# A change to a kernel

A Trainium2 kernel in raw Bass. Each change is traced through the code before it is run; then its result is given, and at the end why.

## The inputs

From the reference program:

~~~python
D_MODEL = 1024
BATCH = 1
SEQ = 256
DEPTH = 2
ROPE_THETA = 10000.0
MLA_HEADS = 8
MLA_NOPE_DIM = 64
MLA_ROPE_DIM = 32
MLA_V_DIM = 64
MLA_Q_RANK = 768
MLA_KV_RANK = 256
Q_BLOCK = 128
NSA_HEADS = 8
NSA_GROUPS = 2
NSA_HEADS_PER_GROUP = NSA_HEADS // NSA_GROUPS
NSA_HEAD_DIM = 64
CMP_BLOCK = 32
CMP_STRIDE = 16
CMP_HIDDEN = 2 * NSA_HEAD_DIM
SEL_BLOCK = 64
SEL_TOPN = 16
WINDOW = 512
NSA_Q_CHUNK = 64
FORCE_SCORE = 1e9
PEER_HEADS = 8
PEER_KEY_DIM = 128
PEER_N_KEYS = 128
PEER_N_EXPERTS = PEER_N_KEYS * PEER_N_KEYS
PEER_TOPK = 16
PEER_TOKEN_CHUNK = 128
DEEPNORM_ALPHA = (2 * DEPTH) ** 0.25
DEEPNORM_BETA = (8 * DEPTH) ** -0.25
LN_EPS = 1e-5
RMS_EPS = 1e-6
NEG_BIG = -1e30
MLA_MIX = MLA_HEADS * MLA_V_DIM
NSA_MIX = NSA_HEADS * NSA_HEAD_DIM
IN_WIDTHS = (MLA_Q_RANK, MLA_KV_RANK, MLA_ROPE_DIM, NSA_MIX,
             6 * NSA_GROUPS * NSA_HEAD_DIM, 3 * NSA_HEADS, 2 * D_MODEL)
IN_WIDTH = sum(IN_WIDTHS)
kernel_name = "hybrid_mla_nsa_peer_deepnorm"
~~~

The reference program's inputs, by name, type and shape:

~~~text
x: float32 [1, 256, 1024]
positions: int32 [1, 256]
ln_in_g: float32 [1024]
ln_in_b: float32 [1024]
w_in: float32 [2, 1024, 4408]
mla_q_norm: float32 [2, 768]
mla_w_uq: float32 [2, 768, 768]
mla_kv_norm: float32 [2, 256]
mla_w_ukv: float32 [2, 256, 1024]
nsa_cmp_k_pe: float32 [2, 32, 64]
nsa_cmp_k_w1: float32 [2, 2048, 128]
nsa_cmp_k_w2: float32 [2, 128, 64]
nsa_cmp_v_pe: float32 [2, 32, 64]
nsa_cmp_v_w1: float32 [2, 2048, 128]
nsa_cmp_v_w2: float32 [2, 128, 64]
w_branch_mla: float32 [2, 512, 1024]
w_branch_nsa: float32 [2, 512, 1024]
w_out: float32 [2, 1024, 1024]
ln1_g: float32 [2, 1024]
ln1_b: float32 [2, 1024]
peer_w_query: float32 [2, 1024, 1024]
peer_sub_keys: float32 [2, 8, 2, 128, 64]
peer_u: float32 [2, 16384, 1024]
peer_v: float32 [2, 16384, 1024]
ln2_g: float32 [2, 1024]
ln2_b: float32 [2, 1024]
~~~

## The kernel

This version passes the check below. Parts that the changes do not touch are left out, as marked.

~~~python
from contextlib import ExitStack
import numpy as np
import concourse.bass as bass
from concourse import mybir
F32 = mybir.dt.float32
F32R = mybir.dt.float32r
I32 = mybir.dt.int32
U32 = mybir.dt.uint32
BF16 = mybir.dt.bfloat16
ALU = mybir.AluOpType
ACT = mybir.ActivationFunctionType
AX = mybir.AxisListType
P = 128
SEQ, D, DEPTH = 256, 1024, 2
TT = SEQ // P
DK = D // P
HEADS = 8
NOPE, ROPE, VDIM = 64, 32, 64
QKD = NOPE + ROPE
Q_RANK, KV_RANK = 768, 256
HD = 64
# ... lines 22 to 24 left out
NKEYS, TOPK = 128, 16
# ... lines 26 to 41 left out
ROT = HEADS + 3 * GROUPS
COLS_B = [(C_KV + GW, GW), (C_KV + 3 * GW, GW), (C_KR, ROPE), (C_NG, 3 * HEADS)]
WB = 2 * GW + ROPE + 3 * HEADS
SLOTS = 4
# ... lines 46 to 58 left out
T_U = FRONT
T_V = T_U + NKEYS
NT = T_V + NKEYS
TURNS = NT // SLOTS
AHEAD = 3
assert NT % SLOTS == 0 and FRONT % SLOTS == 0
A_LAT, A_RMS, A_B, A_HID, A_KCVC, A_CS, A_ATT, A_BR, A_PQ, A_SCR, A_U, A_G = (
    0, 8, 12, 17, 19, 20, 24, 43, 50, 58, 62, 190)
ATT_ORDER = "F0 F1 O0 F2 O1 F3 O2 F4 -- F5 O3 F6 -- F7 O4 O5 O6 M0 O7".split()
O_STEPS = [2 if k in (2, 3) else 1 for k in range(8)]
# ... lines 69 to 78 stand in the diff
NTR = 46
W_A, W_UQ, W_UKV, W_OUT, W_V = range(5)
NWIDE = 5
R_LAT, R_LN1, R_LN2 = TT, TT + 1, 2 * TT + 1
OPEN = 1
UNITS = [("mla", 0), ("mla", 1), ("sel", 0), ("win", 0), ("sel", 1), ("win", 1)]
NU = len(UNITS) * TT
O_OF = [0, 1, 2, 2, 3, 3]
def unit(u):
    tt, i = divmod(u, len(UNITS))
    kind, hg = UNITS[i]
    tr = [X_AT + u] if tt == 0 else [X_AT + 6 + 2 * (u - 6), X_AT + 7 + 2 * (u - 6)]
# ... lines 91 to 94 left out
EARLY_TURNS = 24
# ... lines 96 to 101 left out
def nth_split(n):
    first = n // SLOTS * SLOTS
# ... lines 104 to 106 left out
FIRST = First(0)
# ... lines 108 to 111 left out
class Steps:
    def __init__(self, eng, sem, base, per_pass, apart=None):
        self.eng, self.sem, self.base, self.per_pass, self.n = eng, sem, base, per_pass, 0
        self.apart = apart
    def link(self, ins):
        ins.then_inc(self.sem, 1)
        self.n += 1
        self.eng.wait_ge(self.sem, self.base + self.n)
        if self.apart is not None:
            self.eng.sem_inc(self.apart, 1)
    def mark(self, ins):
        ins.then_inc(self.sem, 1)
        self.n += 1
    def settle(self):
        self.eng.wait_ge(self.sem, self.base + self.n)
        if self.apart is not None:
            self.eng.sem_inc(self.apart, 1)
    def end(self):
        assert self.n == self.per_pass, (self.n, self.per_pass)
def build(nc, t, out):
    with ExitStack() as ctx:
        def sem(name):
            return ctx.enter_context(nc.semaphore(name))
        base = 16512
        def at(name, shape, dt, offset):
            return nc.alloc_sbuf_tensor_at(name, shape, dt, offset=base + offset)
        K = 1024
        big = at("big", [P, NKEYS // JB, SEQ // TB, JB, TB], F32, 0)
# ... lines 140 to 148 left out
        qT = at("qT", [P, HEADS, SEQ], F32, 32 * K)
        kT = at("kT", [P, HEADS, SEQ], F32, 40 * K)
        ln_par = at("ln_par", [P, 2, D], F32, 40 * K)
        own_raw = at("own_raw", [P, 1024], F32, 32 * K)
        own_lo = at("own_lo", [P, 1024], F32R, 32 * K)
# ... lines 154 to 159 stand in the diff
        v_win = at("v_win", [P, TT, GW], F32, 55 * K)
        v_sel = at("v_sel", [P, TT, GW], F32, 56 * K)
# ... lines 162 to 189 left out
        where = [o]
        def small(name, shape, dt=F32):
            size = int(np.prod(shape[1:])) * (2 if dt == BF16 else 4)
            got = at(name, shape, dt, where[0])
            where[0] += (size + 31) // 32 * 32
            assert base + where[0] <= 229344
            return got
        ident = small("ident", [P, P])
        iota = small("iota", [P, P])
# ... lines 199 to 208 left out
        neg_half = small("neg_half", [P, 4])
        picks = small("picks", [P, 3, TT, P])
# ... lines 211 to 224 stand in the diff
        r_pos = small("r_pos", [P, TOPK], U32)
        r_ab = small("r_ab", [P, 2, TOPK], U32)
        r_abf = small("r_abf", [P, 2, TOPK])
        first_i = at("first_i", [P, 4, P], F32, where[0])
# ... lines 229 to 233 left out
        gsum = small("gsum", [P, TT * HEADS])
# ... lines 235 to 252 left out
        pos_f = small("pos_f", [P, TT])
# ... lines 254 to 259 stand in the diff
        loaded = [sem(f"loaded{s}") for s in range(SLOTS)]
# ... lines 261 to 265 left out
        acc_read = [sem("acc_read0"), sem("acc_read1")]
# ... lines 267 to 309 left out
        best_ready = sem("best_ready")
        quarter_read = sem("quarter_read")
        gate_exp = sem("gate_exp")
# ... lines 313 to 317 left out
        whole_ready = sem("whole_ready")
# ... lines 319 to 324 left out
        route_step = sem("route_step")
        ln_step = sem("ln_step")
# ... lines 327 to 332 stand in the diff
        def _(sp):
            for free in slot_free:
                sp.sem_inc(free, OPEN)
            for tt in range(TT):
# ... lines 337 to 348 stand in the diff
                sp.dma_start(raw[:, s], src).then_inc(loaded[s], 16)
            def load_part(l, n, width):
                s = n % SLOTS
                sp.wait_ge(slot_free[s], OPEN + l * TURNS + n // SLOTS)
                sp.dma_start(raw[:, s, :width], t["front"][l, n, :, :width]).then_inc(loaded[s], 16)
            def load_past_own(l, first):
                for n in range(first, first + SLOTS):
                    if n == first + SLOTS - 1:
                        sp.wait_ge(slot_free[SLOTS - 1], OPEN + l * TURNS + n // SLOTS)
                        sp.sem_inc(loaded[SLOTS - 1], 16)
                    load_tile(l, n, t["front"][l, n])
            for l in range(DEPTH):
# ... lines 361 to 368 left out
                for c in range(N_BR):
                    n = T_BR + c
                    sp.wait_ge(slot_free[n % SLOTS], OPEN + l * TURNS + n // SLOTS)
                    sp.dma_start(raw[:, n % SLOTS], t["front"][l, T_BR + 2 * (c % 4) + c // 4]).then_inc(loaded[n % SLOTS], 16)
                for n in range(T_OUT, T_OUT + SLOTS):
                    load_tile(l, n, t["front"][l, n])
                sp.dma_start(own_raw[:], t["front"][l, T_PQ - 1]).then_inc(own_loaded, 16)
                for n in range(T_OUT + SLOTS, T_PQ - 1):
                    load_tile(l, n, t["front"][l, n])
# ... lines 378 to 389 stand in the diff
            for c in range(2):
                sp.wait_ge(x_ready, last + 2 + c + 1)
                sp.dma_start(out[:, 1, 512 * c:512 * c + 512], xs[:, 1, 512 * c:512 * c + 512]).then_inc(stored, 16)
# ... lines 393 to 399 stand in the diff
            ln_load(0)
            pst.link(nc.gpsimd.memset(ident[:], 0.0))
            pst.link(nc.gpsimd.affine_select(ident[:], ident[:], [[-1, P]], ALU.not_equal, 1.0, 0, 1))
            pst.link(nc.gpsimd.iota(iota[:], [[1, P]], 0, 0, allow_small_or_imprecise_dtypes=True))
            pst.link(nc.gpsimd.memset(causal[:], 0.0))
            pst.link(nc.gpsimd.affine_select(causal[:], causal[:], [[-1, P]], ALU.is_ge, NEG, 0, 1))
            pst.link(nc.gpsimd.memset(cmask[:], 0.0))
            pst.link(nc.gpsimd.memset(cmask01[:], 1.0))
            pat = [[P, TT], [-CMP_STRIDE, NCMP]]
            pst.link(nc.gpsimd.affine_select(cmask[:], cmask[:], pat, ALU.is_ge, NEG, 1 - CMP_BLOCK, 1))
# ... lines 410 to 415 stand in the diff
                pool.wait_ge(var_ready, n + 1)
# ... lines 417 to 419 left out
            for l in range(DEPTH):
# ... lines 421 to 424 left out
                def load_w1(q):
                    c, part = divmod(q, 4)
                    pool.dma_start(w1[:, c, 4 * part:4 * part + 4], t["cmp_w1"][l, :, c, 4 * part:4 * part + 4]).then_inc(w1_loaded, 16)
# ... lines 428 to 430 left out
                for first, chunks in ((0, range(1, 6)), (6, range(7, 8))):
                    for c in chunks:
                        pool.wait_ge(sq_done, l * N_LAT + c + 1)
                        nc.gpsimd.tensor_tensor(sq[:, first], sq[:, first], sq[:, c], ALU.add).then_inc(sq_sum, 1)
                        if c in (1, 3, 5):
                            load_w1(2 + c // 2)
                        pool.wait_ge(sq_sum, l * 6 + (c if first == 0 else 6))
                rsqrt(l * 5 + R_LAT, 0, 2 * TT)
                load_w1(5)
                for q, n in ((6, T_B), (7, T_B + 2)):
                    pool.wait_ge(slot_free[n % SLOTS], OPEN + l * TURNS + n // SLOTS + 1)
# ... lines 442 to 452 stand in the diff
                    nc.gpsimd.tensor_tensor(rows_i(i, e), iota[:].unsqueeze(1).broadcast_to([P, 4, P]), toks,
                                            ALU.subtract).then_inc(differences_ready, 1)
                differences(FIRST, 0)
                pool.wait_ge(quarter_read, l + 1)
                pool.sem_inc(apart, 1)
                differences(FIRST, 1)
                pool.wait_ge(slot_free[(T_V - 1) % SLOTS], OPEN + l * TURNS + (T_V - 1) // SLOTS + 1)
                pool.sem_inc(apart, 1)
                for e in range(2, HOTS):
                    differences(FIRST, e)
                with pool.Fori(1, NG // HOTS) as i:
                    for e in range(HOTS):
                        pool.wait_ge(acc_ready, l * NREADY + (R_G + 1 - HOTS) + (i * HOTS + e))
# ... lines 466 to 472 left out
        def _(act):
# ... lines 474 to 486 left out
            def tr_copy(l, i, dst, src):
                act.wait_ge(tr_ready, l * NTR + i + 1)
                nc.scalar.activation(dst, src, ACT.Identity).then_inc(tr_read[i % 2], 1)
# ... lines 490 to 495 left out
            for l in range(DEPTH):
                warm_up(ACT.Gelu, l * 2 + 1)
                def transposed_hi(first, tt, dst):
                    for cg in range(2):
                        if tt == 0 or first == X_XT:
                            act.wait_ge(tr_ready, l * NTR + first + 2 * tt + cg + 1)
                            src = tr[:, cg]
                        else:
                            act.wait_ge(wide_x_ready, l * 2 + cg + 1)
                            src = wide[:, 0, 512 * cg:512 * cg + 512]
# ... lines 506 to 590 left out
                def exp_scores(u):
# ... lines 592 to 595 left out
                    for h in range(4):
                        p = place_of(u, h)
                        ins = nc.scalar.activation(sc[:, u % 2, h, :(tt + 1) * P],
                                                   wide[:, u % 2, 256 * p:256 * p + (tt + 1) * P],
                                                   ACT.Exp, bias=negmax[:, u % 2, p:p + 1],
                                                   accum_out=sums[:, u % 2, h:h + 1])
# ... lines 602 to 640 left out
                with act.Fori(0, N_PQ // SLOTS) as i:
                    for e in range(SLOTS):
                        tile_used(l, (i + (T_PQ + e) // SLOTS), (T_PQ + e) % SLOTS)
                        nc.scalar.activation(pqT[:, i * SLOTS + e], acc[:, e % 2, :SEQ],
                                             ACT.Identity).then_inc(acc_read[e % 2], 1)
                        split_hi(l, (i + (T_PQ + e + AHEAD) // SLOTS), (T_PQ + e + AHEAD) % SLOTS)
                for nth, c in enumerate(SCORE_ORDER):
                    act.wait_ge(acc_ready, l * NREADY + R_SCR + 2 * nth + 1)
                    ins = nc.scalar.activation(scr[:, 4 * c:4 * c + 4, 0:P],
                                               score_bank(acc, tr, wide, c, 0).rearrange("p (u n) -> p u n", u=4), ACT.Identity)
                    if c == 1:
                        ins.then_inc(acc_read[0], 2)
                    else:
                        ins.then_inc(scores_copied, 1)
                def gelu_tile(i, e):
                    n = T_U + e
                    tile_used(l, (i * 2 + n // SLOTS), n % SLOTS)
                    nc.scalar.activation(big[:, i * 2 + e // JB, :, e % JB], acc[:, e % 2, :SEQ].rearrange("p (g t) -> p g t", t=TB),
                                         ACT.Gelu).then_inc(acc_read[e % 2], 1)
# ... lines 660 to 671 stand in the diff
                def distances(i, e):
                    act.wait_ge(differences_ready, l * NG + (i * HOTS + (e + 1)))
                    nc.scalar.activation(rows_i(i, e), rows_i(i, e), ACT.Abs).then_inc(distance_done, 1)
                def one_hot(i, e):
                    act.wait_ge(distance_done, l * NG + (i * HOTS + (e + 1)))
                    nc.scalar.activation(rows_i(i, e), rows_i(i, e), ACT.Relu, bias=ones[:, 0:1],
                                         scale=-1.0).then_inc(hot_i_ready, 1)
                for e in range(8):
                    if e == 7:
                        distances(FIRST, 0)
                        one_hot(FIRST, 0)
                        distances(FIRST, 1)
# ... lines 684 to 690 stand in the diff
                for e in range(2, HOTS):
                    distances(FIRST, e)
                    one_hot(FIRST, e)
                distances(1, 0)
                with act.Fori(1, NG // HOTS - 1) as i:
                    for e in range(HOTS):
                        if e + 1 < HOTS:
                            distances(i, e + 1)
                        else:
# ... lines 700 to 719 stand in the diff
                    act.wait_ge(acc_read[b], OPEN + l * (NACC // 2) + NACC // 2)
                for j in range(2):
# ... lines 722 to 727 left out
                with act.Fori(0, NKEYS // SLOTS - 2) as i:
                    for e in range(SLOTS):
                        split_both_hi(i, e)
                for e in range(SLOTS):
# ... lines 732 to 737 stand in the diff
        def _(dve):
            def split_lo(l, q, s):
# ... lines 740 to 756 left out
            def tr_copy(l, i, dst, src):
                dve.wait_ge(tr_ready, l * NTR + i + 1)
                nc.vector.tensor_copy(dst, src).then_inc(tr_read[i % 2], 1)
            def statistics(tt, chain):
                for c in range(2):
                    chain.link(nc.vector.bn_stats(stats[:, tt, c], xs[:, tt, 512 * c:512 * c + 512]))
                dve.sem_inc(apart, 1)
                chain.link(nc.vector.bn_aggr(mv[:, tt], stats[:, tt].rearrange("p c s -> p (c s)")))
            def transposed_lo(layer, nth, g):
# ... lines 766 to 768 left out
                src = tr[:, cg] if narrow else wide[:, 0, 512 * cg:512 * cg + 512]
                part = (slice(None), slice(4 * cg, 4 * cg + 4), slice(tt * P, (tt + 1) * P))
                nc.vector.tensor_tensor(xT_lo[part], src.rearrange("p (c t) -> p c t", c=4), xT_hi[part].bitcast(F32),
                                        ALU.subtract).then_inc(tr_read[cg] if narrow else wide_x_read, 1)
            def normalise(tt, nth, loads, chain, meanwhile=None):
# ... lines 774 to 780 left out
                for c in range(2):
                    half = slice(512 * c, 512 * c + 512)
# ... lines 783 to 800 left out
            for l in range(DEPTH):
                st = Steps(dve, dve_step, l * DVE_STEPS, DVE_STEPS)
                def rotate(dst, src, cos, sin, heads, width, tmp_a, tmp_b, release=None):
# ... lines 804 to 807 left out
                    half = [P, heads, h]
# ... lines 809 to 855 left out
                full, half = [P, ROT, HD], [P, ROT, HD // 2]
                by_cos = rope_a[:].rearrange("p (h d) -> p h d", d=HD)
                by_sin = rope_b[:].rearrange("p (h d) -> p h d", d=HD)
                def cos_products(tt):
                    src = wide[:, tt, :ROT * HD].rearrange("p (h d) -> p h d", d=HD)
                    st.link(nc.vector.tensor_tensor(by_cos, src, cos_n[:, tt].unsqueeze(1).broadcast_to(full), ALU.mult))
                def sin_products(tt):
                    src = wide[:, tt, :ROT * HD].rearrange("p (h d) -> p h d", d=HD)
# ... lines 864 to 930 left out
                for tt in range(TT):
                    dve.wait_ge(wide_read[tt], OPEN + l * NWIDE + W_UQ + 1)
                    part = q_tok[:, tt, :, NOPE:]
# ... lines 934 to 937 left out
                for c in range(2):
                    for par in range(2):
                        rows = slice(par * HD, par * HD + HD)
                        for g in range(GROUPS):
                            src = bass.AP(cmpT[rows, 2 * c + g].tensor, cmpT[rows, 2 * c + g].offset + par,
# ... lines 943 to 999 left out
                def weights_out(u):
                    kind, hg, tt, oi, trs = unit(u)
# ... lines 1002 to 1014 left out
                def output_lo(oi):
# ... lines 1016 to 1018 left out
                    part = (slice(None), i // 2, slice(2 * (i % 2), 2 * (i % 2) + 2), slice(tt * P, (tt + 1) * P))
# ... lines 1020 to 1062 left out
                def add_and_norm(nth, last_tile, use, request, loads, meanwhile=None, summed=None):
                    for tt in range(TT):
# ... lines 1065 to 1068 left out
                        nc.vector.scalar_tensor_tensor(out=xs[:, tt], in0=xs[:, tt], scalar=ALPHA, in1=wide[:, tt],
                                                       op0=ALU.mult, op1=ALU.add).then_inc(wide_read[tt], 1)
# ... lines 1071 to 1085 left out
                for nth, c in enumerate(SCORE_ORDER):
                    dve.wait_ge(acc_ready, l * NREADY + R_SCR + 2 * nth + 2)
                    ins = nc.vector.tensor_copy(scr[:, 4 * c:4 * c + 4, P:],
                                                score_bank(acc, tr, wide, c, 1).rearrange("p (u n) -> p u n", u=4))
                    if c == 1:
                        ins.then_inc(acc_read[1], 2)
                    else:
                        ins.then_inc(scores_copied, 1)
                dve.wait_ge(scores_copied, l * 6 + 6)
                for b in range(2):
# ... lines 1096 to 1102 stand in the diff
                    unit_gates = picks[:, 2].rearrange("p t (h k) -> p (t h) k", k=TOPK)[:, i]
                    r_s = scr[:, i].rearrange("p (a n) -> p a n", a=2)
                    stages = [
# ... lines 1106 to 1122 left out
                        [lambda: nc.vector.tensor_tensor(
                            r_eq[:], r_abf[:].unsqueeze(3).broadcast_to(k2),
                            iota[:, :TOPK].unsqueeze(1).unsqueeze(1).broadcast_to(k2), ALU.is_equal)],
                        [lambda: nc.vector.tensor_tensor(
# ... lines 1127 to 1137 stand in the diff
                        rt.settle()
                    rt.end()
                def after_route(i, e):
                    n = T_U + e + AHEAD
                    split_lo(l, (i * 2 + n // SLOTS), n % SLOTS)
                after_route(0, 0)
                route(0, 0, (1, 2, 3))
                for i in range(NKEYS // 8 - 2):
# ... lines 1146 to 1162 stand in the diff
                    dve.wait_ge(tr_read[b], OPEN + l * (NTR // 2) + NTR // 2)
                dve.sem_inc(apart, 1)
                def gated_rows(i, e):
# ... lines 1166 to 1173 stand in the diff
                gated_rows(FIRST, 1)
                tile_used(l, (T_V - 1) // SLOTS, (T_V - 1) % SLOTS)
# ... lines 1176 to 1186 stand in the diff
                with dve.Fori(1, NG // HOTS - 1) as i:
                    for e in range(HOTS):
# ... lines 1189 to 1195 stand in the diff
                                            part, ALU.subtract).then_inc(w_half_lo, 1)
                for e in range(HOTS):
                    if e + 2 < HOTS:
                        gated_rows(NG // HOTS - 1, e + 2)
# ... lines 1200 to 1203 left out
                def split_w_lo(i, c, s):
                    dve.wait_ge(w_hi_done, l * NWHOLE + (i * SLOTS + (c - 1)))
                    part = w_hi[:, s].bitcast(F32).rearrange("p (g t) -> p g t", t=TB)
                    nc.vector.tensor_tensor(w_lo[:, s].rearrange("p (g t) -> p g t", t=TB), big[:, i + c // JB, :, c % JB], part,
                                            ALU.subtract).then_inc(w_lo_done, 1)
                for b in range(2):
# ... lines 1210 to 1228 stand in the diff
                add_and_norm(1, NT - 2, W_V, R_LN2, l * 64 + 96,
                             (lambda: transposed_lo(l + 1, 0, 1)) if l + 1 < DEPTH else None,
                             (lambda: transposed_lo(l + 1, 0, 0)) if l + 1 < DEPTH else None)
                st.end()
        @block.tensor
        def _(pe_):
            mm = nc.tensor.matmul
# ... lines 1236 to 1241 left out
            def acc_free(l, use):
                pe_.wait_ge(acc_read[use % 2], OPEN + l * (NACC // 2) + use // 2)
# ... lines 1244 to 1248 left out
            def columns_tile(s, xh, xl, bank, part=None):
                for k in range(DK):
# ... lines 1251 to 1255 left out
                    if part is not None and k == 3:
                        ins.then_inc(part, 1)
# ... lines 1258 to 1278 left out
            for l in range(DEPTH):
# ... lines 1280 to 1413 left out
                def transpose_heads(use, sources, rows):
                    tr_free(l, use)
                    pe_.sem_inc(apart, 1)
                    for j, src in enumerate(sources):
                        ins = nc.tensor.transpose(tr[:rows, use % 2, j * P:(j + 1) * P], src, ident[:])
                    ins.then_inc(tr_ready, 1)
# ... lines 1420 to 1469 left out
                for i in range(HEADS):
                    tt, pair = divmod(i, 4)
                    for par in range(2):
                        g, half = pair // 2, slice(par * HD, par * HD + HD)
# ... lines 1474 to 1479 left out
                def scores(u):
                    kind, hg, tt, oi, trs = unit(u)
# ... lines 1482 to 1497 left out
                    else:
                        for h in range(2):
                            for b in range(2):
                                half = slice(b * HD, b * HD + HD)
# ... lines 1502 to 1507 left out
                def transpose_p(u):
                    kind, hg, tt, oi, trs = unit(u)
# ... lines 1510 to 1512 left out
                def outputs(u):
                    kind, hg, tt, oi, trs = unit(u)
                    bank = O_USE[oi] % 2
                    first = kind != "win"
# ... lines 1517 to 1523 left out
                    if kind == "sel":
# ... lines 1525 to 1529 left out
                        first = False
# ... lines 1531 to 1606 left out
                pe_.sem_inc(apart, 1)
                def pq_tile(i, e):
                    s, q = (T_PQ + e) % SLOTS, (T_PQ + e) // SLOTS
                    pe_.wait_ge(acc_read[e % 2], OPEN + l * (NACC // 2) + (i * 2 + (A_PQ + e) // 2))
# ... lines 1611 to 1618 left out
                for c in SCORE_ORDER:
                    if c == 0:
                        for b in range(2):
                            pe_.wait_ge(acc_read[b], OPEN + l * (NACC // 2) + A_PQ // 2 + 2)
                    elif c == 1:
                        for b in range(2):
                            pe_.wait_ge(acc_read[b], OPEN + l * (NACC // 2) + A_SCR // 2)
# ... lines 1626 to 1633 left out
                def u_tile(i, e, part=None):
                    s, q = (T_U + e) % SLOTS, (T_U + e) // SLOTS
# ... lines 1636 to 1644 stand in the diff
                                 start=False, stop=True, skip_group_check=True)
                    ins.then_inc(apart_j_ready, 1)
                with pe_.Fori(0, NKEYS // 8 - 1) as i:
                    for e in range(8):
                        u_tile(i, e)
                for e in range(8):
# ... lines 1651 to 1665 stand in the diff
                    pe_.wait_ge(hot_j_ready, l * NG + (i * HOTS + (e + 1)))
# ... lines 1667 to 1685 stand in the diff
                    pe_.wait_ge(w_lo_done, l * NWHOLE + (i * SLOTS + (e - 1)))
                    tile_ready(l, (i + q), s)
                    rows_tile(s, w_hi[:, s], w_lo[:, s], first, last, 512, (0, 512), tts)
# ... lines 1689 to 1702 left out
                for tt in range(TT):
                    v_tile(NKEYS // SLOTS - 2, SLOTS - 1, False, False, (tt,))
                    for s in LAST_TURN:
                        n = NT - SLOTS + s
                        pe_.wait_ge(w_lo_done, l * NWHOLE + (n - T_V) - 1)
                        buffers = turn_ready(l, n)
                        act_hi, act_lo = (own_w_hi, own_w_lo) if n in OWN else (w_hi[:, s], w_lo[:, s])
# ... lines 1710 to 1715 stand in the diff
    def columns(w, first, width=P):
        part = w[:, first:first + width]
        return part.reshape(-1, P, width).transpose(1, 0, 2).reshape(P, -1)
# ... lines 1719 to 1772 left out
~~~

## The check

Each version is built for the chip and then run in the instruction-level simulator with its race detector on. The run must end, and the outputs must be finite and agree with the reference within bounds. A version can fail by a data race, a semaphore race, a deadlock, NaN or inf, wrong values, a read of memory that it has not written, or a refusal by the build. The simulator fills memory that was never written with NaN and refuses most reads of bytes that still belong to an earlier tile.

## Change 1, to the kernel above

~~~diff
--- before.py
+++ after.py
@@ -69,10 +69,12 @@
 O_USE = [A_ATT + ATT_ORDER.index(f"O{k}") for k in range(8)]
 BR_USE = [A_ATT + ATT_ORDER.index("M0")] + [A_BR + c for c in range(N_BR - 1)]
 MG_USE = [10, 11, 14, 15, 16, 18, 22, 23] + [A_ATT + ATT_ORDER.index(f"F{k}") for k in range(8)]
-NACC = 254
+NACC = 222
 R_RMS, R_HID, R_KCVC, R_CS, R_O, R_SCR, R_G = 0, 2, 4, 5, 7, 15, 23
-NREADY = R_G + SEQ // 4
-NG = SEQ // 4
+NG = P // 4
+NREADY = R_G + NG
+TABLED = HEADS
+NTABLE = TABLED * TOPK * 16
 HOTS = 4
 JB, TB = 4, 4
 X_XT, X_CD, X_NQ, X_KT, X_Q, X_K, X_HT, X_PC, X_AT, X_XT2, X_PK = 0, 4, 6, 8, 10, 14, 18, 20, 24, 42, 44
@@ -154,6 +156,7 @@
         own_hi = at("own_hi", [P, 1024], F32R, 36 * K)
         own_w_hi = at("own_w_hi", [P, SEQ], F32R, 24 * K)
         own_w_lo = at("own_w_lo", [P, SEQ], F32R, 25 * K)
+        own_gt = at("own_gt", [P, P], F32, 26 * K)
         rot = at("rot", [P, TT, ROT, HD], F32, 48 * K)
         y_mla = at("y_mla", [P, 4, 512], F32, 16 * K)
         mix = at("mix", [P, 2, 2, 512], F32, 48 * K)
@@ -211,14 +214,15 @@
         next_b = small("next_b", [P, P], BF16)
         minus_iota = small("minus_iota", [P, P], BF16)
         ones_b = small("ones_b", [P, P], BF16)
-        places_b = small("places_b", [P, TT, P], BF16)
-        picksT = small("picksT", [P, 3, SEQ])
+        places_b = small("places_b", [P, P], BF16)
+        picksT = small("picksT", [P, 2, P])
         first_j = at("first_j", [P, 4, P], F32, where[0])
         first_rows = small("first_rows", [P, 2, NKEYS])
         r_s2 = small("r_s2", [P, 2, NKEYS])
         r_v = small("r_v", [P, 2, TOPK])
         r_i = small("r_i", [P, 2, TOPK], U32)
         r_if = small("r_if", [P, 2, TOPK])
+        gt = at("gt", [P, SLOTS, P], F32, where[0])
         r_c = small("r_c", [P, TOPK * TOPK])
         r_c2 = small("r_c2", [P, TOPK * TOPK])
         r_best = small("r_best", [P, TOPK])
@@ -254,6 +258,14 @@
         freq = small("freq", [P, 48])
         ang = at("ang", [P, 4, TT, 48], F32, 84 * K)
         warm = small("warm", [P, 2])
+        blank = small("blank", [P, 512])
+        token = small("token", [P, 1])
+        usum = small("usum", [P, TABLED])
+        expert = small("expert", [P, TOPK])
+        spots = small("spots", [P, TABLED, TOPK], U32)
+        table = [nc.dram_tensor(f"table{l}", (P * NKEYS * P, 1), F32, kind="Internal").ap() for l in range(DEPTH)]
+        def table_rows(l):
+            return table[l].rearrange("(i n) o -> i (n o)", i=P)
         acc = ctx.enter_context(nc.psum_tensor("acc", [P, 2, 512], F32))
         tr = ctx.enter_context(nc.psum_tensor("tr", [P, 2, 512], F32))
         wide = ctx.enter_context(nc.psum_tensor("wide", [P, TT, 1024], F32))
@@ -327,6 +339,13 @@
         pool_step = sem("pool_step")
         warm_step = sem("warm_step")
         stored = sem("stored")
+        table_blank = sem("table_blank")
+        unit_exp = sem("unit_exp")
+        spots_ready = sem("spots_ready")
+        table_added = sem("table_added")
+        gates_loaded = [sem(f"gates_loaded{s}") for s in range(SLOTS)]
+        own_gates_loaded = sem("own_gates_loaded")
+        gates_applied = sem("gates_applied")
         apart = sem("apart")
         block = ctx.enter_context(nc.Block())
         @block.sync
@@ -337,12 +356,16 @@
                 sp.dma_start(xs[:, tt], t["x"][:, tt]).then_inc(x_loaded[tt], 16)
             sp.dma_start(pos_i[:], t["positions"]).then_inc(pos_loaded, 16)
             sp.dma_start(freq[:], t["freq"].partition_broadcast(P)).then_inc(pos_loaded, 16)
-            def load(l, src, first, turns, skip=0):
+            def load_gates(l, c, s):
+                sp.dma_start(gt[:, s], table_rows(l)[:, bass.ds(c * P, P)]).then_inc(gates_loaded[s], 16)
+            def load(l, src, first, turns, skip=0, gated=False):
                 with sp.Fori(0, turns) as q:
                     for s in range(SLOTS):
                         turn = l * TURNS + (q + first // SLOTS)
                         sp.wait_ge(slot_free[s], OPEN + turn)
                         sp.dma_start(raw[:, s], src[l, q * SLOTS + (skip + s)]).then_inc(loaded[s], 16)
+                        if gated:
+                            load_gates(l, q * SLOTS + (skip + s), s)
             def load_tile(l, n, src):
                 s = n % SLOTS
                 sp.wait_ge(slot_free[s], OPEN + l * TURNS + n // SLOTS)
@@ -378,12 +401,16 @@
                 load_past_own(l, T_PQ)
                 load(l, t["front"], T_PQ + SLOTS, 1, T_PQ + SLOTS)
                 load(l, t["peer_u"], T_U, NKEYS // SLOTS)
-                load(l, t["peer_v"], T_V, EARLY_TURNS)
+                sp.wait_ge(table_added, (l + 1) * NTABLE)
+                sp.wait_ge(best_ready, l + 1)
+                load(l, t["peer_v"], T_V, EARLY_TURNS, 0, True)
                 sp.wait_ge(w_lo_done, l * NWHOLE + 48)
                 sp.dma_start(own_raw[:], t["peer_v"][l, NKEYS - 1]).then_inc(own_loaded, 16)
-                load(l, t["peer_v"], T_V + EARLY_TURNS * SLOTS, NKEYS // SLOTS - 1 - EARLY_TURNS, EARLY_TURNS * SLOTS)
+                sp.dma_start(own_gt[:], table_rows(l)[:, (NKEYS - 1) * P:]).then_inc(own_gates_loaded, 16)
+                load(l, t["peer_v"], T_V + EARLY_TURNS * SLOTS, NKEYS // SLOTS - 1 - EARLY_TURNS, EARLY_TURNS * SLOTS, True)
                 for n in range(NT - SLOTS, NT - 1):
                     load_tile(l, n, t["peer_v"][l, n - T_V])
+                    load_gates(l, n - T_V, n % SLOTS)
             last = 2 * TT * (2 * DEPTH)
             sp.wait_ge(x_ready, last + 2)
             sp.dma_start(out[:, 0], xs[:, 0]).then_inc(stored, 16)
@@ -393,7 +420,7 @@
             sp.wait_ge(stored, 48)
         @block.gpsimd
         def _(pool):
-            pst = Steps(pool, pool_step, 0, 10)
+            pst = Steps(pool, pool_step, 0, 12)
             def ln_load(i):
                 for r in range(2):
                     pool.dma_start(ln_par[:, r], t["ln"][i, r].partition_broadcast(P)).then_inc(ln_loaded, 16)
@@ -410,6 +437,8 @@
             pst.link(nc.gpsimd.affine_select(cmask01[:], cmask01[:], pat, ALU.is_ge, 0.0, 1 - CMP_BLOCK, 1))
             nc.gpsimd.memset(ones[:], 1.0)
             pst.link(nc.gpsimd.memset(neg_half[:], -0.5))
+            pst.link(nc.gpsimd.memset(blank[:], 0.0))
+            pst.link(nc.gpsimd.iota(token[:], [[0, 1]], 0, 1, allow_small_or_imprecise_dtypes=True))
             pst.end()
             nc.gpsimd.memset(warm[:], 0.0).then_inc(consts_ready, 1)
             def rsqrt(n, a, b):
@@ -442,11 +471,22 @@
                     load_w1(q)
                 pool.wait_ge(tr_ready, l * NTR + X_HT)
                 pool.dma_start(keys[:], t["sub_keys"][l]).then_inc(keys_loaded, 16)
+                for c in range(8):
+                    pool.dma_start(table_rows(l)[:, 2048 * c:2048 * c + 2048].rearrange("i (m n) -> i m n", n=512),
+                                   blank[:].unsqueeze(1).broadcast_to([P, 4, 512])).then_inc(table_blank, 16)
                 pool.wait_ge(acc_ready, l * NREADY + R_SCR)
                 for r in range(2):
                     pool.dma_start(ln_par[:, r], t["ln"][l * 2 + 1, r].partition_broadcast(P)).then_inc(ln_loaded, 16)
                 for tt in range(TT):
                     rsqrt(5 * l + R_LN1 + tt, tt, tt + 1)
+                pool.wait_ge(table_blank, (l + 1) * 8 * 16)
+                for u in range(TABLED):
+                    pool.wait_ge(spots_ready, l * TABLED + u + 1)
+                    for k in range(TOPK):
+                        pool.indirect_dma_start(table[l], bass.IndirectOffsetOnAxis(spots[:, u, k:k + 1], 0),
+                                                picks[:, 2, 0, u * TOPK + k:u * TOPK + k + 1], None,
+                                                compute_op=ALU.add).then_inc(table_added, 16)
+                    pool.wait_ge(table_added, l * NTABLE + (u + 1) * TOPK * 16)
                 pool.wait_ge(tr_read[X_PK % 2], OPEN + l * (NTR // 2) + NTR // 2)
                 def differences(i, e):
                     toks = picksT[:, 0, bass.ds(i * (4 * HOTS) + 4 * e, 4)].unsqueeze(2).broadcast_to([P, 4, P])
@@ -660,12 +700,19 @@
                 def after_gelu(i, e):
                     n = T_U + e + AHEAD
                     split_hi(l, (i * 2 + n // SLOTS), n % SLOTS)
+                def unit_gates_exp(u):
+                    act.wait_ge(route_step, route_base(l, u + 1))
+                    part = picks[:, 2, 0, u * TOPK:(u + 1) * TOPK]
+                    nc.scalar.activation(part, part, ACT.Exp, accum_out=usum[:, u:u + 1]).then_inc(unit_exp, 1)
                 after_gelu(0, 0)
-                for e in range(8):
-                    gelu_tile(0, e)
-                    if e > 0:
-                        after_gelu(0, e)
-                with act.Fori(1, NKEYS // 8 - 1) as i:
+                for i in range(TABLED):
+                    for e in range(8):
+                        gelu_tile(i, e)
+                        if i + e > 0:
+                            after_gelu(i, e)
+                        if e == 6:
+                            unit_gates_exp(i)
+                with act.Fori(TABLED, NKEYS // 8 - 1) as i:
                     for e in range(8):
                         gelu_tile(i, e)
                         after_gelu(i, e)
@@ -684,7 +731,7 @@
                     gelu_tile(NKEYS // 8 - 1, e)
                     if e == 3:
                         act.wait_ge(best_ready, l + 1)
-                        nc.scalar.activation(picks[:, 2], picks[:, 2], ACT.Exp).then_inc(gate_exp, 1)
+                        nc.scalar.activation(picks[:, 2, 1], picks[:, 2, 1], ACT.Exp).then_inc(gate_exp, 1)
                     if e < 7:
                         after_gelu(NKEYS // 8 - 1, e)
                 one_hot(FIRST, 1)
@@ -700,20 +747,20 @@
                             distances(i + 1, 0)
                         one_hot(i, e)
                 def split_w_half_hi(j, tt):
-                    g = slice(tt * (NG // TT), (tt + 1) * (NG // TT))
+                    g = slice(tt * NG, (tt + 1) * NG)
                     nc.scalar.activation(w_hi[:, j, tt * P:(tt + 1) * P].rearrange("p (g t) -> p g t", t=TB), big[:, 0, g, j],
                                          ACT.Identity).then_inc(w_half_hi, 1)
                 for e in range(HOTS):
                     if e + 1 < HOTS:
                         distances(NG // HOTS - 1, e + 1)
                     one_hot(NG // HOTS - 1, e)
-                for b in range(2):
-                    act.wait_ge(acc_read[b], OPEN + l * (NACC // 2) + (A_G + NG // TT) // 2)
+                act.wait_ge(gates_applied, l * NKEYS + 2)
                 act.wait_ge(acc_ready, l * NREADY + R_G + NG - HOTS + 1)
                 for j in range(2):
                     split_w_half_hi(j, 0)
                 after_gelu(NKEYS // 8 - 1, 7)
                 def split_w_hi(i, c, s):
+                    act.wait_ge(gates_applied, l * NKEYS + (i * SLOTS + (c + 1)))
                     nc.scalar.activation(w_hi[:, s].rearrange("p (g t) -> p g t", t=TB), big[:, i + c // JB, :, c % JB],
                                          ACT.Identity).then_inc(w_hi_done, 1)
                 for b in range(2):
@@ -732,6 +779,7 @@
                     split_both_hi(NKEYS // SLOTS - 2, e)
                     if e == 1:
                         split_own_hi(l, 1)
+                act.wait_ge(gates_applied, l * NKEYS + NKEYS)
                 nc.scalar.activation(own_w_hi[:].rearrange("p (g t) -> p g t", t=TB), big[:, NKEYS // JB - 1, :, JB - 1],
                                      ACT.Identity).then_inc(w_hi_done, 1)
         @block.vector
@@ -1096,7 +1144,7 @@
                     dve.wait_ge(acc_read[b], OPEN + l * (NACC // 2) + A_U // 2)
                 dve.sem_inc(apart, 1)
                 def route(i, turn, splits):
-                    rt = Steps(dve, route_step, (l * 16 + i) * ROUTE_STEPS, ROUTE_STEPS, apart)
+                    rt = Steps(dve, route_step, route_base(l, i), route_base(l, i + 1) - route_base(l, i), apart)
                     kk = [P, TOPK, TOPK]
                     k2 = [P, 2, TOPK, TOPK]
                     unit_places = picks[:, 0:2].rearrange("p a t (h k) -> p a (t h) k", k=TOPK)[:, :, i]
@@ -1127,11 +1175,23 @@
                             r_eq[:], r_eq[:], r_if[:].unsqueeze(2).broadcast_to(k2), ALU.mult)],
                         [lambda: nc.vector.tensor_reduce(unit_places, r_eq[:], AX.X, ALU.add)],
                     ]
-                    assert sum(map(len, stages)) == ROUTE_STEPS
+                    u = i - 1
+                    if 0 <= u < TABLED:
+                        tabled = picks[:, 2, 0, u * TOPK:(u + 1) * TOPK]
+                        stages[9].append(lambda: nc.vector.reciprocal(usum[:, u:u + 1], usum[:, u:u + 1]))
+                        stages[10] += [
+                            lambda: nc.vector.tensor_scalar(tabled, tabled, usum[:, u:u + 1], None, ALU.mult),
+                            lambda: nc.vector.scalar_tensor_tensor(
+                                out=expert[:], in0=picks[:, 0, 0, u * TOPK:(u + 1) * TOPK], scalar=128.0,
+                                in1=picks[:, 1, 0, u * TOPK:(u + 1) * TOPK], op0=ALU.mult, op1=ALU.add)]
                     split_after = [round((len(stages) - 1) * (e + 0.5) / len(splits)) for e in range(len(splits))]
                     for g, stage in enumerate(stages):
+                        if g == 9 and 0 <= u < TABLED:
+                            dve.wait_ge(unit_exp, l * TABLED + u + 1)
                         for ins in stage:
                             rt.mark(ins())
+                        if g == 11 and 0 <= u < TABLED:
+                            nc.vector.tensor_scalar(spots[:, u], expert[:], 128.0, token[:], ALU.mult, ALU.add).then_inc(spots_ready, 1)
                         for e in splits:
                             if split_after[e - splits[0]] == g:
                                 after_route(turn, e)
@@ -1146,17 +1206,17 @@
                     route(i + 1, i, range(4, 12))
                 route(NKEYS // 8 - 1, NKEYS // 8 - 2, range(4, 11))
                 nc.vector.tensor_copy(gsum[:, 0:1], gsum[:, 0:1]).then_inc(best_ready, 1)
-                nc.vector.tensor_copy(places_b[:], picks[:, 1]).then_inc(whole_ready, 1)
+                nc.vector.tensor_copy(places_b[:], picks[:, 1, 1]).then_inc(whole_ready, 1)
                 dve.wait_ge(gate_exp, l + 1)
-                g = picks[:, 2].rearrange("p t (h k) -> p (t h) k", k=TOPK)
-                st.link(nc.vector.tensor_reduce(gsum[:], g, AX.X, ALU.add))
-                st.link(nc.vector.reciprocal(gsum[:], gsum[:]))
-                nc.vector.tensor_tensor(g, g, gsum[:].unsqueeze(2).broadcast_to([P, TT * HEADS, TOPK]),
+                g = picks[:, 2, 1].rearrange("p (h k) -> p h k", k=TOPK)
+                st.link(nc.vector.tensor_reduce(gsum[:, :HEADS], g, AX.X, ALU.add))
+                st.link(nc.vector.reciprocal(gsum[:, :HEADS], gsum[:, :HEADS]))
+                nc.vector.tensor_tensor(g, g, gsum[:, :HEADS].unsqueeze(2).broadcast_to([P, HEADS, TOPK]),
                                         ALU.mult).then_inc(picks_ready, 1)
                 after_route(NKEYS // 8 - 1, 3)
-                tr_copy(l, X_PK, picksT[:, 0:2], tr[:, X_PK % 2].rearrange("p (k t) -> p k t", k=2))
+                tr_copy(l, X_PK, picksT[:, 0], tr[:, X_PK % 2, :P])
                 after_route(NKEYS // 8 - 1, 4)
-                tr_copy(l, X_PK + 1, picksT[:, 2], tr[:, (X_PK + 1) % 2, :SEQ])
+                tr_copy(l, X_PK + 1, picksT[:, 1], tr[:, (X_PK + 1) % 2, :P])
                 for e in range(5, 7):
                     after_route(NKEYS // 8 - 1, e)
                 for b in range(2):
@@ -1166,8 +1226,13 @@
                     dve.wait_ge(apart_j_ready, l * NG + (i * HOTS + (e + 1)))
                     nc.vector.scalar_tensor_tensor(
                         out=rows_j(i, e), in0=wide[:, e % HOTS // 2, 512 * (e % 2):512 * (e % 2) + 512].rearrange("p (t j) -> p t j", t=4),
-                        scalar=0.0, in1=picksT[:, 2, bass.ds(i * (4 * HOTS) + 4 * e, 4)].unsqueeze(2).broadcast_to([P, 4, P]),
+                        scalar=0.0, in1=picksT[:, 1, bass.ds(i * (4 * HOTS) + 4 * e, 4)].unsqueeze(2).broadcast_to([P, 4, P]),
                         op0=ALU.is_equal, op1=ALU.mult).then_inc(hot_j_ready, 1)
+                def times_gates(i, c, s):
+                    dve.wait_ge(gates_loaded[s], (l * (NKEYS // SLOTS) + (i + (c // SLOTS + 1))) * 16)
+                    part = big[:, i + c // JB, :NG, c % JB]
+                    nc.vector.tensor_tensor(part, part, gt[:, s].rearrange("p (g t) -> p g t", t=TB),
+                                            ALU.mult).then_inc(gates_applied, 1)
                 gated_rows(FIRST, 0)
                 dve.wait_ge(quarter_read, l + 1)
                 dve.sem_inc(apart, 1)
@@ -1176,11 +1241,13 @@
                 dve.sem_inc(apart, 1)
                 def gate_gelu(i, e):
                     dve.wait_ge(acc_ready, l * NREADY + R_G + 1 + (i * HOTS + e))
-                    part = big[:, :, bass.ds(i * HOTS + e, 1)].rearrange("p a g j t -> p (a g) j t")
+                    part = big[:, :, bass.ds(i * HOTS + (NG + e), 1)].rearrange("p a g j t -> p (a g) j t")
                     nc.vector.tensor_tensor(part, acc[:, e % 2].rearrange("p (t a j) -> p a j t", t=TB, j=JB), part,
                                             ALU.mult).then_inc(acc_read[e % 2], 1)
                 for b in range(2):
                     dve.wait_ge(acc_read[b], OPEN + l * (NACC // 2) + A_G // 2)
+                for c in range(2):
+                    times_gates(0, c, c)
                 for e in range(HOTS):
                     gated_rows(FIRST, e + 2) if e < 2 else gated_rows(1, e - 2)
                     gate_gelu(0, e)
@@ -1189,7 +1256,7 @@
                         gated_rows(i, e + 2)
                         gate_gelu(i, e)
                 def split_w_half_lo(j, tt, nth):
-                    g = slice(tt * (NG // TT), (tt + 1) * (NG // TT))
+                    g = slice(tt * NG, (tt + 1) * NG)
                     dve.wait_ge(w_half_hi, l * 4 + nth + 1)
                     part = w_hi[:, j, tt * P:(tt + 1) * P].bitcast(F32).rearrange("p (g t) -> p g t", t=TB)
                     nc.vector.tensor_tensor(w_lo[:, j, tt * P:(tt + 1) * P].rearrange("p (g t) -> p g t", t=TB), big[:, 0, g, j],
@@ -1210,19 +1277,26 @@
                     dve.wait_ge(acc_read[b], OPEN + l * (NACC // 2) + NACC // 2)
                 for j in range(2):
                     split_w_half_lo(j, 1, 2 + j)
+                times_gates(0, 2, 2)
                 after_route(NKEYS // 8 - 1, 7)
                 split_w_lo(0, 2, 2)
                 with dve.Fori(0, NKEYS // SLOTS - 2) as i:
                     for e in range(SLOTS):
                         n = T_V + e + AHEAD
+                        times_gates(i, e + AHEAD, n % SLOTS)
                         split_lo(l, (i + n // SLOTS), n % SLOTS)
                         split_w_lo(i, e + AHEAD, n % SLOTS)
                 for e in range(SLOTS):
                     c = NKEYS - 2 * SLOTS + e + AHEAD
+                    times_gates(0, c, c % SLOTS)
                     split_lo_of(l, T_V + c)
                     split_w_lo(0, c, c % SLOTS)
                     if c == NKEYS - SLOTS:
                         split_lo_of(l, NT - 1)
+                dve.wait_ge(own_gates_loaded, (l + 1) * 16)
+                own_part = big[:, NKEYS // JB - 1, :NG, JB - 1]
+                nc.vector.tensor_tensor(own_part, own_part, own_gt[:].rearrange("p (g t) -> p g t", t=TB),
+                                        ALU.mult).then_inc(gates_applied, 1)
                 dve.wait_ge(w_hi_done, l * NWHOLE + NKEYS - 2)
                 nc.vector.tensor_tensor(own_w_lo[:].rearrange("p (g t) -> p g t", t=TB), big[:, NKEYS // JB - 1, :, JB - 1],
                                         own_w_hi[:].bitcast(F32).rearrange("p (g t) -> p g t", t=TB), ALU.subtract).then_inc(w_lo_done, 1)
@@ -1636,9 +1710,9 @@
                     pe_.wait_ge(acc_read[e % 2], OPEN + l * (NACC // 2) + (i * 4 + (A_U + e) // 2))
                     tile_ready(l, (i * 2 + q), s)
                     columns_tile(s, xT_hi, xT_lo, e % 2, part)
-                def apart_j(tt, i, e, fresh):
+                def apart_j(i, e, fresh):
                     dst = wide[:, e // 2, 512 * (e % 2):512 * (e % 2) + 512].rearrange("p (t j) -> p t j", t=4)
-                    ins = mm(dst, places_b[:, tt], next_b[:, bass.ds(i * (4 * HOTS) + 4 * e, 4)].unsqueeze(2).broadcast_to([P, 4, P]),
+                    ins = mm(dst, places_b[:], next_b[:, bass.ds(i * (4 * HOTS) + 4 * e, 4)].unsqueeze(2).broadcast_to([P, 4, P]),
                              start=fresh, stop=not fresh, skip_group_check=True)
                     if fresh:
                         ins = mm(dst, ones_b[0:1], minus_iota[0:1].unsqueeze(1).broadcast_to([1, 4, P]),
@@ -1651,15 +1725,15 @@
                     u_tile(NKEYS // 8 - 1, e, quarter_read if e == 7 else None)
                     if e == 4:
                         pe_.wait_ge(best_ready, l + 1)
-                        transpose_heads(X_PK, [picks[:, a, tt] for a in range(2) for tt in range(TT)], P)
+                        transpose_heads(X_PK, [picks[:, 0, 1]], P)
                     if e == 5:
                         pe_.wait_ge(picks_ready, l + 1)
-                        transpose_heads(X_PK + 1, [picks[:, 2, tt] for tt in range(TT)], P)
+                        transpose_heads(X_PK + 1, [picks[:, 2, 1]], P)
                     if e == 6:
                         pe_.wait_ge(whole_ready, 4 + l + 1)
                         wide_free(l, W_V)
                         for q in range(HOTS):
-                            apart_j(0, 0, q, True)
+                            apart_j(0, q, True)
                 def gates_of(i, e):
                     pe_.wait_ge(acc_read[e % 2], OPEN + l * (NACC // 2) + (i * 2 + (A_G + e) // 2))
                     pe_.wait_ge(hot_i_ready, l * NG + (i * HOTS + (e + 1)))
@@ -1667,19 +1741,15 @@
                     for r in range(4):
                         ins = mm(acc[:, e % 2, r * P:(r + 1) * P], rows_i(i, e)[:, r], rows_j(i, e)[:, r], start=True, stop=True)
                     ins.then_inc(acc_ready, 1)
-                def step(i, nxt, fresh=False):
+                def step(i, nxt):
                     for e in range(HOTS):
                         gates_of(i, e)
                         if nxt is not None:
-                            apart_j(*nxt, e, fresh)
-                half = NG // HOTS // TT
-                step(FIRST, (0, 1))
-                with pe_.Fori(1, half - 1) as i:
-                    step(i, (0, i + 1))
-                step(half - 1, (1, 0), True)
-                with pe_.Fori(half, 2 * half - 1) as i:
-                    step(i, (1, i - (half - 1)))
-                step(2 * half - 1, None)
+                            apart_j(nxt, e, False)
+                step(FIRST, 1)
+                with pe_.Fori(1, NG // HOTS - 1) as i:
+                    step(i, i + 1)
+                step(NG // HOTS - 1, None)
                 pe_.sem_inc(apart, 1)
                 def v_tile(i, e, first, last, tts=range(TT)):
                     s, q = (T_V + e) % SLOTS, (T_V + e) // SLOTS
@@ -1710,6 +1780,8 @@
                         rows_tile(s, act_hi, act_lo, False, s == LAST_TURN[-1], 512, (0, 512), (tt,), buffers)
 DVE_STEPS = 74
 ROUTE_STEPS = 24
+def route_base(l, i):
+    return l * (16 * ROUTE_STEPS + 3 * TABLED) + i * ROUTE_STEPS + 3 * min(max(i - 1, 0), TABLED)
 def lay_out(a):
     L = DEPTH
     w_in = a["w_in"]
~~~

### Trace

1. The hunks in order.
- Constants: `NG` 64→32, `NACC` 254→222, `NREADY` = 23+32; new `TABLED` = 8, `NTABLE` = 2048.
- SBUF: `own_gt` at 26K; `places_b` and `picksT` shrink; `gt` overlays `r_c`/`r_c2`; new `blank`, `token`, `usum`, `expert`, `spots`; one DRAM table per layer.
- Ten semaphores, among them `gates_loaded[0..3]`, `own_gates_loaded` and `gates_applied`.
- SP: `load_gates`, `gated` in `load`, two waits before the V loads, the `own_gt` load, gates for the last three tiles.
- Pool: two more constants, table blanking, 128 accumulating scatters per layer.
- ACT: `unit_gates_exp` in eight U turns, Exp on token half 1 only, waits on `gates_applied`.
- DVE: extra route steps, `spots`, the half-size gate sum, `times_gates`, `gate_gelu` on groups NG and up.
- PE: single transposes, `apart_j` without `tt`, a shorter `step` loop.
- `route_base`.

2. Counts. `A_G` = 190 and 190+32 = 222 = `NACC`. Pool's loop runs `Fori(1, 8)` with `R_G + 1 - HOTS + (i*4+e)`; its last value is R_G-3+31 = R_G+28, below R_G+32. PE issues `step(FIRST, 1)`, then i = 1..6 with nxt = 2..7, then `step(7, None)`. `gates_of` therefore runs 32 times. `pst` has 10+2 links against 12. These agree.

3. Route steps. For i = 1..8, u = 0..7, three marks are added: `reciprocal`, `tabled` and `expert`. `route_base(l, i)` adds 3*min(max(i-1,0),8), so base(2)-base(1) = 27 and base(9)-base(8) = 27, while base(10)-base(9) = 24. The per-layer stride is 16*24+24. `spots` is unmarked and increments `spots_ready`. Each stage ends at `rt.settle()`, so `usum` is complete before stage 10 and `expert` before stage 11. The count closes.

4. Can `unit_exp` block? DVE in route(u+1), stage 9, waits for `l * TABLED + u + 1`. ACT issues that Exp after gelu tile (u, 6), waiting for `route_base(l, u + 1)`, the end of route u. That gelu needs the low split of U tile 8u+6, which is `after_route(u, 3)`, issued before route(u+1). ACT's `after_gelu(u, 6)` takes tile 8u+9, whose slot was last held by tile 8u+5, also already split. ACT reaches the Exp without DVE passing stage 9. No cycle here.

5. Scatter addresses. `expert` = 128*i+j and `spots` = 128*expert+token, at most 2,097,151, exact in fp32 (below 2^24, as the Trainium skill's VectorE page requires). The table view puts i on rows and j*128+token on columns; `load_gates(c)` reads columns of j = c. `big` has partition i and tile index j, and `times_gates` covers `:NG` groups of four, tokens 0..127. The layout matches.

6. Could accumulates collide? The skill's DMA page says an accumulate reads and later writes its destination, so overlapping ones lose additions. Within one DMA the tokens differ. Among the 16 DMAs of a head, a token's top-k pairs are distinct positions, so the cells differ. Between heads a cell may repeat, and `pool.wait_ge(table_added, l * NTABLE + (u + 1) * TOPK * 16)` waits for the full total. Blanking is closed by `pool.wait_ge(table_blank, (l + 1) * 8 * 16)`, and the SP reads by `sp.wait_ge(table_added, (l + 1) * NTABLE)`.

7. Do the delayed V loads deadlock? `best_ready` comes after `route(15, 14, range(4, 11))`, whose last split is `after_route(14, 10)`, U tile 112+13 = 125. V tile 0 is first needed by `after_route(15, 5)`, after `best_ready`. ACT's V tile 0 split is `after_gelu(15, 5)`, after its `best_ready` wait at e = 3. No cycle.

8. Overlays. `gt` takes 4*128*4 = 2048 bytes, exactly `r_c` plus `r_c2`; SP fills it only after `best_ready`, when every route has settled. `own_gt` at 26K lies in `big` group 6 (24K to 28K, tiles 24..27); it is loaded after `w_lo_done` reaches `l * NWHOLE + 48`, by which tile 49's low split is done. Both close.

9. Does `gates_loaded[s]` keep pace with its wait? The wait is `dve.wait_ge(gates_loaded[s], (l * (NKEYS // SLOTS) + (i + (c // SLOTS + 1))) * 16)`, which assumes 32 loads per slot per layer. The loads: 24 early turns over all four slots, then `NKEYS // SLOTS - 1 - EARLY_TURNS` = 7 turns over all four, so 31 each. Then `for n in range(NT - SLOTS, NT - 1)` loads NT-4, NT-3 and NT-2, slots 0, 1 and 2. Those slots reach 32. Tile NT-1, slot 3, goes through `own_gt` and increments `own_gates_loaded`. Slot 3 gets 31 loads per layer.

10. Layer 0 on slot 3: c = 3 waits for 16, and the last, c = 123, waits for 31*16 = 496. Both are met. In layer 1, c = 3 waits for (32+1)*16 = 528. Layer 0 left 496, and loading c = 3 makes 512. The wait needs one more load, c = 7.

11. Can c = 7 be loaded meanwhile? SP at q = 1, s = 3 first does `sp.wait_ge(slot_free[s], OPEN + turn)`, which holds back a reload of `raw[:, 3]` until V tile 3 has been used. `slot_free`'s increment is in left-out lines, but either candidate is blocked: DVE's `split_lo` of tile 3 follows `times_gates(i, e + AHEAD, n % SLOTS)` in DVE order, and PE's v tile 3 waits on `w_lo_done`, which comes from `split_w_lo`, also later on DVE. ACT's high split of the activations for c = 3 also waits for `gates_applied` l*128+4, which this blocked instruction would supply.

12. Is there compensation? `sp.sem_inc(loaded[SLOTS - 1], 16)` in `load_past_own` raises `loaded[3]`, the raw tile counter, for the tile of the front that goes to `own_raw`. No hunk adds to `gates_loaded[3]`, and the semaphore is new, so unchanged left-out lines cannot name it. The missing 16 stays missing.

13. Remaining places. `gates_applied`: c = 0, 1 precede `gate_gelu`, c = 2 follows the second half splits, then c = 3..126, then the own tile, 128 per layer, matching ACT's waits. Reuse of `gt[s]` follows the v tile that depends on `times_gates`. The SBUF growth is a few hundred bytes; the total cannot be formed from the printed lines.

14. Weighing. Layer 0 traces through, with no overlap or unordered access found. In layer 1, DVE stops at `times_gates` for c = 3, waiting for 528 with 512 present, while SP waits for slot 3 to be released; PE and ACT then stop behind them. This holds on every schedule. The forecast is a deadlock in the second layer.

Verdict before the run: it deadlocks (chance of passing: 3 in 100).

### Result

The version deadlocked.

~~~text
DeadlockException: Deadlock detected!
simulate(): machine quiescent with 5 timeline(s) still parked — deadlock:
  Core 0: DVE waits for SP, SP waits for PE, PE waits for DVE.
  The program has branches, so an instruction said to be still to come may never run.
  Core 0: DVE is stuck at I-14214 (FusedRegOps, just before kernel.py:1234): gates_loaded3 (Sem187) is 512 and must be >= 528. SP I-824 (DMACopy, kernel.py:360) adds 16 on each pass of its loop, and SP is stuck in that loop at I-14111; 1 more instruction would add to it.
  Core 0: SP is stuck at I-14111 (FusedRegOps, just before kernel.py:366): slot_free3 (Sem110) is 131 and must be >= 132. PE I-13832 (Matmult, kernel.py:1339) would add 1, but comes 12 instructions after I-13820, where PE is stuck; 3 more instructions would add to it.
  Core 0: PE is stuck at I-13820 (EventSemaphore, just before kernel.py:1339): w_lo_done (Sem173) is 127 and must be >= 128. DVE I-7995 (TensorTensor, kernel.py:1274) would add 1, but comes 5 instructions after I-14214, where DVE is stuck; 8 more instructions would add to it.
  Core 0: PL is stuck at I-1990 (DMACopy, kernel.py:509): w_lo_done (Sem173) is 127 and must be >= 174. DVE I-7995 (TensorTensor, kernel.py:1274) would add 1, but comes 5 instructions after I-14214, where DVE is stuck; 8 more instructions would add to it.
  Core 0: ACT is stuck at I-14177 (FusedRegOps, just before kernel.py:764): gates_applied (Sem189) is 131 and must be >= 132. DVE I-7973 (TensorTensor, kernel.py:1234) would add 1, but comes 1 instruction after I-14214, where DVE is stuck; 8 more instructions would add to it.
~~~

## Trying a fix

Steps 9 and 10 found this fault: DVE's line, `gates_loaded3` at 512 with 528 needed, is tile c = 3 of layer 1 against 31 loads counted as 32. SP, PE and ACT wait behind it. The repair gives slot 3 a per-layer base of 31.

~~~diff
--- before.py
+++ after.py
@@ -1230,5 +1230,6 @@
                         op0=ALU.is_equal, op1=ALU.mult).then_inc(hot_j_ready, 1)
                 def times_gates(i, c, s):
-                    dve.wait_ge(gates_loaded[s], (l * (NKEYS // SLOTS) + (i + (c // SLOTS + 1))) * 16)
+                    turns = NKEYS // SLOTS - (1 if s == SLOTS - 1 else 0)
+                    dve.wait_ge(gates_loaded[s], (l * turns + (i + (c // SLOTS + 1))) * 16)
                     part = big[:, i + c // JB, :NG, c % JB]
                     nc.vector.tensor_tensor(part, part, gt[:, s].rearrange("p (g t) -> p g t", t=TB),
~~~

Layer 1, c = 3 now waits for (31 + 1) * 16 = 512, the value present, and c = 123 for 62 * 16 = 992, the last one loaded. Slots 0 to 2 keep 32, and layer 0 is unchanged. No increment or memory is added, so no new race arises. The remaining risk is a fault in layer 1 or wrong output values, since the run stopped before both; layer 0 ran through, which makes a pass likely. Chance of passing: 85 in 100.

The patched version passed the check.

The patch cures the fault: the check passes in both layers with slot 3's base at 31 loads per layer. It adds no order and gives up no overlap, since only the wait's count changed. That no increment is added does not by itself rule out a race, because a lower target can let a wait pass too early; here 512 counts exactly layer 0's 31 loads and the load of c = 3, and SP loads c = 7 only after `slot_free[3]` shows that V tile 3 has been used. An SP `sem_inc` of 16 on `gates_loaded[3]` could supply the missing increment instead, if ordered after that slot's 31 loads of the layer have landed or after the DVE waits that count them. The patched version was not run on a chip.

## Why change 1 failed

A wait can pass only if increments that do not themselves depend on it can reach its target; by the code's own arithmetic, slot 3 falls one load of 16 short of that in layer 1. Before the change there was no `gates_loaded` to miscount, and for the front's own tile `T_PQ - 1` the line `sp.sem_inc(loaded[SLOTS - 1], 16)` made up the skipped load. A chip run (not run) would hang as well: the Trainium skill's page on hangs names unsatisfiable semaphore waits as a cause.

The trace in hindsight. Steps 9 and 10 decided it and hold. Step 11 left open where `slot_free` is raised, since those lines are left out; the message settles it as a PE matmul, one of the two candidates named. Step 12's finding of no compensation is confirmed by the count in the message. The recounts hold: 222 for `NACC`, 27 marks for routes 1 to 8, 128 increments of `gates_applied` per layer and tile 49 at `w_lo_done` 48. Step 13's growth in SBUF comes to 384 bytes. No second fault was named, and the patched version, which differs only in the wait, passed.

To carry over. When a wait's target grows by a fixed count per layer, or per pass of any loop, count the increments that each semaphore really receives over one whole pass, leaving out any tile whose load raises another semaphore, and test the first wait of the second pass.
